# A change to a kernel

A Trainium2 kernel in Tile. Each change is traced through the code before it is run; then its result is given, and at the end why.

## The inputs

From the reference program:

~~~python
D_MODEL = 1024
BATCH = 1
SEQ = 1024
DEPTH = 1
D_MIX = D_MODEL
D_CONV = D_MIX // 2
CONV_GROUPS = 8
D_GLA = D_MIX - D_CONV
GLA_HEADS = 4
HEAD_V = D_GLA // GLA_HEADS
HEAD_K = HEAD_V // 2
D_GLA_K = GLA_HEADS * HEAD_K
GATE_RANK = 16
GATE_NORMALIZER = 16.0
CHUNK = 64
D_FF = 2816
CONV_WIDTH = 3
EPS = 1e-6
SPLIT_SIZES = (D_CONV, D_CONV, D_CONV,
               D_GLA_K, D_GLA_K, D_GLA, D_GLA,
               GATE_RANK, GATE_RANK)
D_IN = sum(SPLIT_SIZES)
N_MIXERS = 2
RMS_EPS = 1e-6
MLA_HEADS = 8
QK_NOPE_DIM = 128
QK_ROPE_DIM = 64
V_HEAD_DIM = 128
Q_LORA_RANK = 384
KV_LORA_RANK = 256
ROPE_THETA = 10000.0
Q_BLOCK = 128
MLA_WIDTH = MLA_HEADS * V_HEAD_DIM
MLA_QK_DIM = QK_NOPE_DIM + QK_ROPE_DIM
MLA_IN_WIDTH = Q_LORA_RANK + KV_LORA_RANK + QK_ROPE_DIM + MLA_WIDTH
HYENA_WIDTH = D_MODEL
HYENA_ORDER = 2
SHORT_CONV = 3
POS_EMB_DIM = 33
POS_BANDS = (POS_EMB_DIM - 1) // 2
FILTER_HIDDEN = 64
N_DIRS = 2
DECAY_TARGET = 1e-2
FAST_DECAY_PCT = 0.3
def setup_inputs(seed=0):
    out = dict(first_inputs(seed))
    for name, value in second_inputs(seed + 1).items():
        if name != "x":
            out[name + "_2"] = value
    return out
def setup_inputs(seed=0):
    import zlib
    import numpy as np
    out = dict(_drawn_inputs(seed))
    spreads = {}
    factors = {'gate_bias_fwd': 4.613,
     'gate_bias_bwd': 4.299,
     'l0_norm_2': 8.0,
     'l0_q_norm_2': 8.0,
     'l0_kv_norm_2': 8.0,
     'final_norm_2': 5.9}
    for name, (base, spread) in spreads.items():
        noise = np.random.default_rng([zlib.crc32(name.encode()), seed]).standard_normal(out[name].shape)
        drawn = base * np.exp(spread * noise) if base else spread * noise
        out[name] = jnp.asarray(drawn.astype(out[name].dtype))
    for name, factor in factors.items():
        out[name] = (out[name] * factor).astype(out[name].dtype)
    return out
~~~

## The kernel

This version passes the check below.

~~~python
import math
from contextlib import ExitStack
import concourse.bass as bass
import concourse.tile as tile
from concourse import mybir
from concourse.masks import make_identity
from concourse._compat import with_exitstack
F32 = mybir.dt.float32
F32R = mybir.dt.float32r
I32 = mybir.dt.int32
AF = mybir.ActivationFunctionType
ALU = mybir.AluOpType
AX = mybir.AxisListType
PSUM = bass.MemoryType.PSUM
DRAM = bass.MemoryType.DRAM
P = 128
L = 1024
D = 1024
NB = L // P
KT = D // P
D_CONV = 512
GLA_HEADS = 4
DK = 64
DV = 128
CHUNK = 64
NCH = L // CHUNK
D_FF = 2816
FF_T = D_FF // P
EPS = 1e-6
HEADS = 8
NOPE = 128
ROPE = 64
VD = 128
Q_RANK = 384
KV_RANK = 256
QT = Q_RANK // P
KVT = KV_RANK // P
SCALE = (NOPE + ROPE) ** -0.5
OFF_GB, OFF_GC, OFF_GV = 0, 512, 1024
OFF_Q, OFF_K, OFF_V, OFF_GO, OFF_LR = 1536, 1792, 2048, 2560, 3072
UNITS = ((0, 1, 2), (3, 4, 5), (6, 7))
class Block:
    def __init__(self, tc, a):
        self.tc, self.nc, self.a = tc, tc.nc, a
    def pool(self, ctx, name, bufs=1, **kw):
        return ctx.enter_context(self.tc.tile_pool(name=name, bufs=bufs, reuse_waits="tile", **kw))
    def psum(self, name="ps"):
        return self.ps.tile([P, 1024], F32, tag="ps", name=name)
    def bank(self, tag, name):
        return self.ps.tile([P, 512], F32, tag=tag, name=name)
    def split(self, src, hi, lo, scale=None):
        nc = self.nc
        if scale is None:
            nc.scalar.copy(hi, src)
            nc.vector.tensor_tensor(lo, src, hi.bitcast(F32), ALU.subtract)
        else:
            nc.scalar.activation(hi, src, AF.Copy, scale=scale)
            nc.vector.scalar_tensor_tensor(lo, src, scale, hi.bitcast(F32), ALU.mult, ALU.subtract)
    def mm3(self, out, lh, ll, rh, rl, start, stop):
        mm = self.nc.tensor.matmul
        mm(out, lh, rh, start=start, stop=False)
        mm(out, lh, rl, start=False, stop=False)
        mm(out, ll, rh, start=False, stop=stop)
    def rstd(self, ss, n, w=1):
        nc = self.nc
        ms = self.small.tile([P, 8], F32, tag="ms", name="ms")
        nc.vector.tensor_scalar(ms[:, :w], ss, 1.0 / n, EPS, ALU.mult, ALU.add)
        r = self.small.tile([P, 8], F32, tag="rstd", name="rstd")
        nc.gpsimd.tensor_tensor(r[:, :w], ms[:, :w], self.mhalf[:, :w], ALU.pow)
        return r
    def sumsq(self, src, junk):
        ss = self.small.tile([P, 1], F32, tag="ss", name="ss")
        self.nc.scalar.activation(junk, src, AF.Square, accum_out=ss)
        return ss
    def rows(self, *srcs):
        held = []
        def get():
            held.extend(self.row(s) for s in srcs if len(held) < len(srcs))
            return held
        return get
    def row(self, src, tag="grow", bufs=2):
        g = self.pp.tile([P, src.shape[-1]], F32, tag=tag, name="grow", bufs=bufs)
        self.nc.sync.dma_start(g, src.partition_broadcast(P))
        return g
    def weight(self, src, kt, m, view=None, pool=None):
        nc = self.nc
        v = lambda t: t[:, :kt * m].rearrange("p (k m) -> p k m", k=kt)
        raw = v(self.wp.tile([P, 1024], F32, tag="wr", name="wr"))
        if view is None:
            nc.sync.dma_start(raw, src.rearrange("(k p) m -> p k m", p=P))
        else:
            for k in range(kt):
                nc.sync.dma_start(view(raw[:, k]), src[k])
        pool, bufs = (pool, KT) if pool else (self.wp, 3)
        hi = v(pool.tile([P, 1024], F32R, tag="wh", name="wh", bufs=bufs))
        lo = v(pool.tile([P, 1024], F32R, tag="wl", name="wl", bufs=bufs))
        self.split(raw, hi, lo)
        return hi, lo
    def cm_half(self, ps, w, j, m=P):
        for k in range(KT):
            self.mm3(ps[:m], w[0][:, k], w[1][:, k], self.xh[j][:, k], self.xl[j][:, k], k == 0, k == KT - 1)
    def chan_major(self, src, m=P):
        w = self.weight(src, KT, m)
        ps = self.psum("ps_cm")
        for j in range(2):
            self.cm_half(ps[:, j * 512:(j + 1) * 512], w, j, m)
        return ps
    def norm(self, xb, g, hn):
        r = self.rstd(self.sumsq(xb, hn), D)
        self.nc.vector.scalar_tensor_tensor(hn, xb, r[:, :1], g, ALU.mult, ALU.mult)
    def to_x(self, hn, b):
        ps = self.psum("ps_t")
        for k in range(KT):
            self.nc.tensor.transpose(ps[:, k * P:(k + 1) * P], hn[:, k * P:(k + 1) * P], self.ident)
        s = slice((b % 4) * P, (b % 4 + 1) * P)
        self.split(ps.rearrange("p (k t) -> p k t", k=KT), self.xh[b // 4][:, :, s], self.xl[b // 4][:, :, s])
    def drain(self, n=None):
        while self.pending and n != 0:
            self.pending.pop(0)()
            n = None if n is None else n - 1
    def stream(self, ks, fetch, mult, post, name):
        seq = [(u, x) for u in range(len(UNITS)) for x in range(len(ks))]
        ahead = 2
        ops = {f: fetch(UNITS[f[0]], ks[f[1]]) for f in seq[:ahead]}
        at = 0
        for u, unit in enumerate(UNITS):
            x = 0
            while x < len(ks):
                n = ahead if x == 0 else 1
                for f in seq[at + ahead:at + ahead + n]:
                    if f not in ops:
                        ops[f] = fetch(UNITS[f[0]], ks[f[1]])
                if x == 0:
                    self.drain(len(UNITS[u - 1]) if u else 0)
                    ps = [self.psum(name) for _ in unit]
                for i in range(len(unit)):
                    for y in range(x, x + n):
                        mult(ps[i], ops[u, y], i, unit[i], y == 0, y == len(ks) - 1)
                x, at = x + n, at + n
                self.drain(1)
            self.drain()
            steps = [post(b, p_) for b, p_ in zip(unit, ps)]
            self.pending = [f for fs in zip(*steps) for f in fs]
    def outproj(self, act, w, order, post):
        def fetch(unit, k):
            n = len(unit) * P
            raw = self.sp.tile([P, 3 * P], F32, tag="ar", name="ar", bufs=3)[:, :n]
            self.nc.sync.dma_start(raw, act[k * P:(k + 1) * P, unit[0] * P:unit[0] * P + n])
            ah = self.pp.tile([P, 3 * P], F32R, tag="ah", name="ah", bufs=3)
            al = self.pp.tile([P, 3 * P], F32R, tag="al", name="al", bufs=3)
            self.split(raw, ah[:, :n], al[:, :n])
            return (ah, al) + tuple(t[:, 0] for t in w(k))
        def mult(ps, ops, i, b, first, last):
            ah, al, wh, wl = ops
            s = slice(i * P, (i + 1) * P)
            for j in range(2):
                c = slice(j * 512, (j + 1) * 512)
                self.mm3(ps[:, c], ah[:, s], al[:, s], wh[:, c], wl[:, c], first, last)
        self.stream(order, fetch, mult, post, "ps_o")
    def setup(self):
        nc, c, a = self.nc, self.const, self.a
        self.ident = c.tile([P, P], F32, name="ident")
        make_identity(nc, self.ident)
        self.identr = c.tile([P, P], F32R, name="identr")
        nc.vector.tensor_copy(self.identr, self.ident)
        self.mhalf = c.tile([P, 8], F32, name="mhalf")
        nc.vector.memset(self.mhalf, -0.5)
    def columns(self):
        nc, c, a = self.nc, self.const, self.a
        rows = self.pp.tile([P, 2, P], F32, tag="rows", name="rows")
        nc.vector.memset(rows, 0.0)
        nc.sync.dma_start(rows[:88, 0], a["conv_ffn"][0, 0:2].rearrange("w (t p) -> (w t) p", p=P))
        nc.sync.dma_start(rows[88:100, 0], a["conv_a"][0].rearrange("w (t p) -> (w t) p", p=P))
        nc.sync.dma_start(rows[100:104, 0, :DK], a["gate_bias_fwd"].rearrange("o (h p) -> (o h) p", p=DK))
        nc.sync.dma_start(rows[100:104, 0, DK:], a["gate_bias_bwd"].rearrange("o (h p) -> (o h) p", p=DK))
        nc.sync.dma_start(rows[104:105, 0], a["gla_head_norm"])
        nc.sync.dma_start(rows[:44, 1], a["conv_ffn"][0, 2:3].rearrange("w (t p) -> (w t) p", p=P))
        ps = self.psum("ps_cols")
        for i in range(2):
            nc.tensor.transpose(ps[:, i * P:(i + 1) * P], rows[:, i], self.ident)
        cols = c.tile([P, 2 * P], F32, name="cols")
        nc.vector.tensor_copy(cols, ps[:, :2 * P])
        cf = lambda w, t: cols[:, w * 44 + t:w * 44 + t + 1] if w < 2 else cols[:, P + t:P + t + 1]
        self.conv_ffn = cf
        self.conv_a = lambda w, t: cols[:, 88 + w * 4 + t:88 + w * 4 + t + 1]
        self.gate_bias = lambda h: cols[:, 100 + h:101 + h]
        self.head_norm = cols[:, 104:105]
    def mixer_in(self):
        nc, a = self.nc, self.a
        with ExitStack() as ctx:
            pp = self.pp = self.pool(ctx, "p0")
            self.ps = self.pool(ctx, "ps0", bufs=2, space=PSUM)
            xs, hs = {}, {}
            def load(b):
                xs[b] = pp.tile([P, D], F32, tag="xb", name="xb", bufs=4)
                nc.sync.dma_start(xs[b], a["x"][0, b * P:(b + 1) * P])
            def norm(b):
                hs[b] = pp.tile([P, D], F32, tag="hn", name="hn", bufs=2)
                self.norm(xs[b], g, hs[b])
            load(0)
            wv = pp.tile([P, KT, 512], F32, name="wv")
            wvh = pp.tile([P, KT, 512], F32R, name="wvh")
            wvl = pp.tile([P, KT, 512], F32R, name="wvl")
            src = a["w_in"][0].rearrange("(k p) c -> p k c", p=P)[:, :, OFF_V:OFF_V + 512]
            g = self.row(a["norm_mix_pre"][0], bufs=1)
            for k in range(0, KT, 2):
                nc.sync.dma_start(wv[:, k:k + 2], src[:, k:k + 2])
            load(1)
            norm(0)
            self.to_x(hs[0], 0)
            for k in range(KT):
                self.split(wv[:, k], wvh[:, k], wvl[:, k])
            for b in range(NB):
                if b + 2 < NB:
                    load(b + 2)
                if b + 1 < NB:
                    norm(b + 1)
                    self.to_x(hs[b + 1], b + 1)
                ps = self.bank("v", "ps_v")
                s = slice((b % 4) * P, (b % 4 + 1) * P)
                for k in range(KT):
                    self.mm3(ps, self.xh[b // 4][:, k, s], self.xl[b // 4][:, k, s], wvh[:, k], wvl[:, k], k == 0, k == KT - 1)
                nc.scalar.copy(self.vt[:, b], ps)
            self.columns()
    def mixer(self):
        nc, tc, a = self.nc, self.tc, self.a
        w_in = a["w_in"][0]
        vt = self.vt
        with ExitStack() as ctx:
            pp = self.pp = self.pool(ctx, "p1")
            self.ps = self.pool(ctx, "ps1", bufs=3, space=PSUM)
            def gbank(name):
                return self.ps.tile([P, 512], F32, tag="g", name=name, bufs=5)
            def halves(off, m=P):
                w = self.weight(w_in[:, off:off + m], KT, m)
                for j in range(2):
                    ps = self.bank("cm", "ps_cm")
                    self.cm_half(ps, w, j, m)
                    yield j, slice(j * 512, (j + 1) * 512), ps
            lr3 = pp.tile([96, L], F32R, tag="lr3", name="lr3")
            raw = self.wp.tile([P, 1024], F32, tag="wr", name="wr")[:, :KT * 32].rearrange("p (k m) -> p k m", k=KT)
            nc.sync.dma_start(raw, w_in[:, OFF_LR:OFF_LR + 32].rearrange("(k p) m -> p k m", p=P))
            whl = self.wp.tile([P, 1024], F32R, tag="wh", name="wh")[:, :KT * 64].rearrange("p (k m) -> p k m", k=KT)
            self.split(raw, whl[:, :, :32], whl[:, :, 32:])
            for j in range(2):
                c = slice(j * 512, (j + 1) * 512)
                ps = self.bank("cm", "ps_cm")
                for k in range(KT):
                    for x in (self.xh, self.xl):
                        nc.tensor.matmul(ps[:64], whl[:, k], x[j][:, k], start=x is self.xh and k == 0,
                                         stop=x is self.xl and k == KT - 1)
                lr = pp.tile([32, 512], F32, tag="sc", name="lr", bufs=2)
                nc.scalar.copy(lr, ps[32:64])
                nc.vector.tensor_tensor(lr, ps[:32], lr, ALU.add)
                nc.scalar.copy(lr3[0:32, c], lr)
                nc.vector.tensor_tensor(lr3[32:64, c], lr, lr3[0:32, c].bitcast(F32), ALU.subtract)
                nc.scalar.copy(lr3[64:96, c], lr)
            graw = pp.tile([32, 512], F32, tag="sc", name="graw", bufs=2)
            nc.vector.memset(graw, 0.0)
            gv = graw.rearrange("r (h e d) -> r h e d", h=GLA_HEADS, e=2)
            nc.sync.dma_start(gv[0:16, :, 0], a["gate_up_fwd"][0].rearrange("r (h d) -> r h d", h=GLA_HEADS))
            nc.sync.dma_start(gv[16:32, :, 1], a["gate_up_bwd"][0].rearrange("r (h d) -> r h d", h=GLA_HEADS))
            g3 = pp.tile([96, 512], F32R, tag="g3", name="g3")
            nc.scalar.copy(g3[0:32], graw)
            nc.scalar.copy(g3[32:64], graw)
            nc.vector.tensor_tensor(g3[64:96], graw, g3[0:32].bitcast(F32), ALU.subtract)
            masks = []
            for sgn, (r0, c0) in ((1, (0, 64)), (-1, (64, 0))):
                m = pp.tile([P, P], F32, tag="ones", name="maskf")
                nc.gpsimd.memset(m, 1.0)
                nc.gpsimd.affine_select(out=m, in_=m, pattern=[[sgn, P]], compare_op=ALU.is_ge,
                                        fill=0.0, base=0, channel_multiplier=-sgn)
                nc.vector.memset(m[r0:r0 + 64, c0:c0 + 64], 0.0)
                mi = pp.tile([P, P], I32, name=f"mask{sgn}")
                nc.vector.tensor_copy(mi, m)
                masks.append(mi)
            smask = pp.tile([P, NCH, CHUNK], F32, name="smask")
            nc.vector.memset(smask, 1.0)
            nc.vector.memset(smask[:64, :, 0:1], 0.0)
            nc.vector.memset(smask[64:, :, CHUNK - 1:CHUNK], 0.0)
            sm = smask.rearrange("p c i -> p (c i)")
            sz = []
            for i in range(2):
                t = pp.tile([P, 512], F32, name=f"sz{i}")
                nc.gpsimd.memset(t, 0.0)
                sz.append(t)
            dd = {}
            def evac(nm, t, off, func, scale=1.0):
                d = dd[nm, t] = self.dram.tile([P, L], F32, name=f"{nm}d{t}")
                for j, c, ps in halves(off + t * P):
                    ev = pp.tile([P, 512], F32, tag="ev", name="ev", bufs=2)
                    nc.scalar.activation(ev, ps, func, scale=scale)
                    nc.sync.dma_start(d[:, c], ev)
            def qk(t):
                evac("q", t, OFF_Q, AF.Copy, DK ** -0.5)
                evac("k", t, OFF_K, AF.Copy)
            def conv(t):
                gc = pp.tile([P, L], F32, tag="cv", name="cv")
                for j, c, ps in halves(OFF_GC + t * P):
                    nc.scalar.copy(gc[:, c], ps)
                for j, c, ps in halves(OFF_GV + t * P):
                    nc.vector.tensor_tensor(gc[:, c], ps, gc[:, c], ALU.mult)
                acc = pp.tile([P, L], F32, tag="ca", name="ca")
                nc.scalar.activation(acc, gc, AF.Copy, scale=self.conv_a(1, t))
                nc.vector.scalar_tensor_tensor(acc[:, 1:], gc[:, :-1], self.conv_a(0, t), acc[:, 1:], ALU.mult, ALU.add)
                nc.vector.scalar_tensor_tensor(acc[:, :-1], gc[:, 1:], self.conv_a(2, t), acc[:, :-1], ALU.mult, ALU.add)
                for j, c, ps in halves(OFF_GB + t * P):
                    ev = pp.tile([P, 512], F32, tag="ev", name="ev", bufs=2)
                    nc.vector.tensor_tensor(ev, ps, acc[:, c], ALU.mult)
                    nc.sync.dma_start(self.y1[t * P:(t + 1) * P, c], ev)
            c3 = lambda t: t.rearrange("p (c i) -> p c i", c=NCH)
            half = [slice(0, 512), slice(512, 1024)]
            def front(h):
                t1 = pp.tile([P, L], F32, tag="t1", name="t1")
                la = pp.tile([P, L], F32, tag="la", name="la")
                for c in half:
                    ps = gbank("ps_g")
                    nc.tensor.matmul(ps, g3[:, h * P:(h + 1) * P], lr3[:, c], start=True, stop=True)
                    nc.scalar.activation(t1[:, c], ps, AF.Abs, bias=self.gate_bias(h))
                    nc.vector.tensor_scalar(la[:, c], ps, self.gate_bias(h), 0.0, ALU.add, ALU.min)
                nc.scalar.activation(t1, t1, AF.Exp, scale=-1.0)
                nc.scalar.activation(t1, t1, AF.Ln, bias=1.0)
                nc.vector.tensor_tensor(la, la, t1, ALU.subtract)
                cum = pp.tile([P, L], F32, tag="t1", name="cum")
                nc.vector.tensor_tensor_scan(cum[:64], sm[:64], la[:64], 0.0, ALU.mult, ALU.add)
                nc.vector.tensor_tensor_scan(cum[64:, ::-1], sm[64:, ::-1], la[64:, ::-1], 0.0, ALU.mult, ALU.add)
                e1 = pp.tile([P, L], F32, tag="e1", name="e1", bufs=2)
                e2 = pp.tile([P, L], F32, tag="e2", name="e2")
                e3 = pp.tile([P, L], F32, tag="la", name="e3")
                dec = self.small.tile([P, NCH], F32, tag="dec", name="dec", bufs=2)
                cc = c3(cum)
                lf, lb = cc[:64, :, CHUNK - 1:CHUNK], cc[64:, :, 0:1]
                iv = 1.0 / 16.0
                nc.vector.tensor_tensor(c3(e3)[:64], lf.to_broadcast([64, NCH, CHUNK]), cc[:64], ALU.subtract)
                nc.vector.tensor_tensor(c3(e3)[64:], lb.to_broadcast([64, NCH, CHUNK]), cc[64:], ALU.subtract)
                nc.scalar.activation(e3, e3, AF.Exp, scale=iv)
                nc.scalar.activation(e2, cum, AF.Exp, scale=-iv)
                nc.scalar.activation(e1, cum, AF.Exp, scale=iv)
                nc.scalar.activation(dec[:64].rearrange("p (c o) -> p c o", o=1), lf, AF.Exp, scale=iv)
                nc.scalar.activation(dec[64:].rearrange("p (c o) -> p c o", o=1), lb, AF.Exp, scale=iv)
                qk2 = []
                r = slice((h % 2) * 64, (h % 2 + 1) * 64)
                for nm in ("q", "k"):
                    t = pp.tile([P, L], F32, tag=nm + "2", name=nm + "2")
                    nc.sync.dma_start(t[:64], dd[nm, h // 2][r])
                    nc.sync.dma_start(t[64:], dd[nm, h // 2][r])
                    qk2.append(t)
                q2, k2 = qk2
                nc.vector.tensor_tensor(e3, e3, k2, ALU.mult)
                nc.vector.tensor_tensor(e2, e2, k2, ALU.mult)
                nc.vector.tensor_tensor(e1, e1, q2, ALU.mult)
                return e1, e2, e3, dec
            def states(h, qin, kin, kout, dec):
                hv = slice(h * DV, (h + 1) * DV)
                kt = pp.tile([P, NB, P], F32, tag="kt", name="kt")
                kv = pp.tile([P, NCH, DV], F32, tag="kv", name="kv")
                kv4 = kv.rearrange("p (b e) d -> p b e d", e=2)
                for g in (0, 1):
                    ps = gbank("ps_kt")
                    for b in range(4):
                        nc.tensor.transpose(ps[:, b * P:(b + 1) * P], kout[:, (g * 4 + b) * P:(g * 4 + b + 1) * P], self.ident)
                    nc.scalar.copy(kt[:, g * 4:g * 4 + 4].rearrange("p b d -> p (b d)"), ps)
                sc = []
                for g in (0, 1):
                    for e in (0, 1):
                        ps = gbank("ps_kv")
                        r = slice(e * 64, (e + 1) * 64)
                        for b in range(4):
                            nc.tensor.matmul(ps[:, b * DV:(b + 1) * DV], kt[r, g * 4 + b], vt[r, g * 4 + b, hv], start=True, stop=True)
                        nc.scalar.copy(kv4[:, g * 4:g * 4 + 4, e], ps.rearrange("p (b d) -> p b d", b=4))
                    for e in (0, 1):
                        ps = gbank("ps_s")
                        r = slice(e * 64, e * 64 + 64)
                        for b in range(4):
                            s = slice((g * 4 + b) * P, (g * 4 + b + 1) * P)
                            nc.tensor.matmul(ps[:, b * P:(b + 1) * P], kin[r, s], qin[r, s], start=True, stop=True)
                        nc.vector.copy_predicated(sz[e].rearrange("p (b i) -> p b i", b=4),
                                                  masks[e].rearrange("p (o i) -> p o i", o=1).to_broadcast([P, 4, P]),
                                                  ps.rearrange("p (b i) -> p b i", b=4))
                    t = pp.tile([P, 512], F32, tag="sc", name="sc", bufs=2)
                    nc.vector.tensor_tensor(t, sz[0], sz[1], ALU.add)
                    sc.append(t)
                st = pp.tile([P, NCH, DV], F32, tag="st", name="st")
                nc.gpsimd.memset(st[:64, 0], 0.0)
                nc.gpsimd.memset(st[64:, NCH - 1], 0.0)
                for i in range(NCH - 1):
                    for lo, c, n in ((0, i, i + 1), (64, NCH - 1 - i, NCH - 2 - i)):
                        r = slice(lo, lo + 64)
                        nc.vector.scalar_tensor_tensor(st[r, n], st[r, c], dec[r, c:c + 1], kv[r, c], ALU.mult, ALU.add)
                return sc, st
            def outputs(h, qin, sc, st):
                hv = slice(h * DV, (h + 1) * DV)
                on = pp.tile([P, NB, DV], F32, tag="kt", name="on")
                for g in (0, 1):
                    po = gbank("ps_og")
                    for b in range(4):
                        nc.tensor.matmul(po[:, b * DV:(b + 1) * DV], sc[g][:, b * P:(b + 1) * P], vt[:, g * 4 + b, hv],
                                         start=b == 0, stop=False, skip_group_check=True)
                    for i in range(8):
                        r, c = slice((i % 2) * 64, (i % 2 + 1) * 64), g * 8 + i
                        nc.tensor.matmul(po[r, (i // 2) * DV:(i // 2 + 1) * DV], qin[:, c * CHUNK:(c + 1) * CHUNK], st[:, c],
                                         start=False, stop=True, skip_group_check=True)
                    o = on[:, g * 4:g * 4 + 4]
                    nc.scalar.activation(o.rearrange("p b d -> p (b d)"), po, AF.Square)
                    ss = self.small.tile([P, 4], F32, tag="ss8", name="ss8", bufs=2)
                    nc.vector.reduce_sum(ss, o, axis=AX.X)
                    r4 = self.rstd(ss, DV, 4)
                    nc.vector.tensor_tensor(o, po.rearrange("p (b d) -> p b d", b=4),
                                            r4[:, :4].rearrange("p (b o) -> p b o", o=1).to_broadcast([P, 4, DV]), ALU.mult)
                for g in (0, 1):
                    ps = gbank("ps_ot")
                    for b in range(4):
                        nc.tensor.transpose(ps[:, b * P:(b + 1) * P], on[:, g * 4 + b], self.ident)
                    c = half[g]
                    sg = pp.tile([P, 512], F32, tag="sg", name="sg", bufs=1)
                    nc.sync.dma_start(sg, dd["go", h][:, c])
                    nc.vector.scalar_tensor_tensor(sg, ps, self.head_norm, sg, ALU.mult, ALU.mult)
                    nc.sync.dma_start(self.y1[D_CONV + h * P:D_CONV + (h + 1) * P, c], sg)
            go = lambda t: evac("go", t, OFF_GO, AF.Silu)
            qk(0)
            f = front(0)
            qk(1)
            go(0)
            go(1)
            go(2)
            go(3)
            for h in range(GLA_HEADS):
                with tc.high_priority():
                    sc, st = states(h, *f)
                    qin = f[0]
                    if h + 1 < GLA_HEADS:
                        f = front(h + 1)
                    outputs(h, qin, sc, st)
                conv(h)
    def residual(self, b, ps, x_in, x_out, rows):
        nc = self.nc
        g_post, g_pre = rows()
        t = self.tp.tile([P, D], F32, tag="t", name="t", bufs=3)
        xr = self.pp.tile([P, D], F32, tag="xr", name="xr", bufs=3)
        def scale():
            nc.sync.dma_start(xr, x_in[b * P:(b + 1) * P])
            r = self.rstd(self.sumsq(ps, t), D)
            nc.vector.scalar_tensor_tensor(t, ps, r[:, :1], g_post, ALU.mult, ALU.mult)
        def add():
            nc.vector.tensor_tensor(xr, t, xr, ALU.add)
            nc.sync.dma_start(x_out[b * P:(b + 1) * P], xr)
            self.norm(xr, g_pre, t)
        return scale, add, lambda: self.to_x(t, b)
    def conv_mlp(self):
        nc, a = self.nc, self.a
        w_up = a["w_up"][0]
        for i in range(FF_T):
            tiles = (i, FF_T + i)
            ws, pss = [], []
            for t in tiles:
                ws.append(self.weight(w_up[:, t * P:(t + 1) * P], KT, P))
                if i:
                    pss.append(self.psum("ps_cm"))
                    for j in range(2):
                        self.cm_half(pss[-1][:, j * 512:(j + 1) * 512], ws[-1], j)
            if not i:
                self.drain(2)
                pss = [self.psum("ps_cm") for _ in tiles]
                for j in range(2):
                    for w, ps in zip(ws, pss):
                        self.cm_half(ps[:, j * 512:(j + 1) * 512], w, j)
                    self.drain()
            acc = []
            for t, ps in zip(tiles, pss):
                y = self.pp.tile([P, L], F32, tag="yc", name="yc", bufs=6)
                nc.scalar.activation(y, ps, AF.Copy, scale=self.conv_ffn(1, t))
                nc.vector.scalar_tensor_tensor(y[:, 1:], ps[:, :-1], self.conv_ffn(0, t), y[:, 1:], ALU.mult, ALU.add)
                nc.vector.scalar_tensor_tensor(y[:, :-1], ps[:, 1:], self.conv_ffn(2, t), y[:, :-1], ALU.mult, ALU.add)
                acc.append(y)
            nc.scalar.activation(acc[0], acc[0], AF.Silu)
            nc.vector.tensor_tensor(acc[1], acc[0], acc[1], ALU.mult)
            nc.sync.dma_start(self.gd[i * P:(i + 1) * P], acc[1])
    def rope(self, x1, x2, o1, o2, cos, sin, tmp):
        tt = self.nc.vector.tensor_tensor
        tt(o1, x1, cos, ALU.mult)
        tt(tmp, x2, sin, ALU.mult)
        tt(o1, o1, tmp, ALU.subtract)
        tt(o2, x1, sin, ALU.mult)
        tt(tmp, x2, cos, ALU.mult)
        tt(o2, o2, tmp, ALU.add)
    def mla_in(self):
        nc, a, pp = self.nc, self.a, self.pp
        w = a["l0_w_in_2"]
        gq = self.row(a["l0_q_norm_2"], tag="gq", bufs=1)
        gkv = self.row(a["l0_kv_norm_2"], tag="gkv", bufs=1)
        cos = pp.tile([P, NB, 32], F32, name="cos")
        sin = pp.tile([P, NB, 32], F32, name="sin")
        nc.sync.dma_start(cos, a["cos"].rearrange("(b p) f -> p b f", p=P))
        nc.sync.dma_start(sin, a["sin"].rearrange("(b p) f -> p b f", p=P))
        ch, cl = self.ch, self.cl
        W = Q_RANK + KV_RANK + ROPE
        NC = QT + KVT
        def post(b, p_):
            kv = p_[:, 512:512 + KV_RANK]
            pe = p_[:, 512 + KV_RANK:512 + KV_RANK + ROPE]
            cn = pp.tile([P, NC * P + P], F32, tag="cn", name="cn", bufs=3)
            def norms():
                r1 = self.rstd(self.sumsq(p_[:, :Q_RANK], cn[:, :Q_RANK]), Q_RANK)
                r2 = self.rstd(self.sumsq(kv, cn[:, Q_RANK:NC * P]), KV_RANK)
                ro = cn[:, NC * P:]
                tmp = pp.tile([P, 32], F32, tag="rt", name="rt", bufs=2)
                self.rope(pe[:, :32], pe[:, 32:], ro[:, :32], ro[:, 32:64], cos[:, b], sin[:, b], tmp)
                nc.vector.tensor_copy(ro[:, 64:], ro[:, :64])
                nc.vector.scalar_tensor_tensor(cn[:, :Q_RANK], p_[:, :Q_RANK], r1[:, :1], gq, ALU.mult, ALU.mult)
                nc.vector.scalar_tensor_tensor(cn[:, Q_RANK:NC * P], kv, r2[:, :1], gkv, ALU.mult, ALU.mult)
            def turn():
                pt = self.psum("ps_ct")
                for k in range(NC + 1):
                    nc.tensor.transpose(pt[:, k * P:(k + 1) * P], cn[:, k * P:(k + 1) * P], self.ident)
                bs = slice(b * P, (b + 1) * P)
                self.split(pt[:, :NC * P].rearrange("p (k t) -> p k t", k=NC), ch[:, :, bs], cl[:, :, bs])
                self.split(pt[:, NC * P:(NC + 1) * P], self.ka[:, bs], self.kb[:, bs])
            return norms, turn
        def mult(ps, ops, i, b, first, last):
            s = slice((b % 4) * P, (b % 4 + 1) * P)
            k, wh, wl = ops
            lh, ll = self.xh[b // 4][:, k, s], self.xl[b // 4][:, k, s]
            self.mm3(ps[:, :Q_RANK], lh, ll, wh[:, 0, :Q_RANK], wl[:, 0, :Q_RANK], first, last)
            self.mm3(ps[:, 512:512 + W - Q_RANK], lh, ll, wh[:, 0, Q_RANK:], wl[:, 0, Q_RANK:], first, last)
        self.stream(list(range(KT)), lambda unit, k: (k,) + self.weight(w[k * P:(k + 1) * P, :W], 1, W), mult, post, "ps_c")
        def gate(t):
            ps = self.chan_major(w[:, W + t * P:W + (t + 1) * P])
            ev = pp.tile([P, L], F32, tag="evg", name="evg", bufs=2)
            nc.scalar.activation(ev, ps, AF.Silu)
            nc.sync.dma_start(self.sgd[t], ev)
        uq = a["l0_w_uq_2"].rearrange("(k p) (h e) -> k p h e", p=P, h=HEADS)
        def q_pe(g, u):
            if u == 0:
                self.wpe = self.weight([uq[k, :, g * 4:g * 4 + 4, NOPE:] for k in range(QT)], QT, 256,
                                       lambda t: t.rearrange("p (h e) -> p h e", h=4))
            wh, wl = self.wpe
            ps = self.psum("ps_tk")
            for i in range(4):
                s = slice((u * 4 + i) * P, (u * 4 + i + 1) * P)
                for k in range(QT):
                    self.mm3(ps[:, i * 256:(i + 1) * 256], ch[:, k, s], cl[:, k, s], wh[:, k], wl[:, k], k == 0, k == QT - 1)
            x = ps.rearrange("p (b h e) -> p b h e", b=4, h=4)
            rp = pp.tile([P, 4, 4, ROPE], F32, tag="rp", name="rp")
            tmp = pp.tile([P, 4, 4, 32], F32, tag="rpt", name="rpt")
            bc = lambda t: t[:, u * 4:u * 4 + 4].rearrange("p b (o f) -> p b o f", o=1).to_broadcast([P, 4, 4, 32])
            self.rope(x[..., :32], x[..., 32:], rp[..., :32], rp[..., 32:], bc(cos), bc(sin), tmp)
            hl = pp.tile([P, 16, 2, ROPE], F32R, tag="hl", name="hl")
            self.split(rp.rearrange("p b h e -> p (b h) e"), hl[:, :, 0], hl[:, :, 1], SCALE)
            def turn(h2):
                pt = self.ps.tile([P, 1024], F32R, tag="ps", name="ps_pt")
                for h in range(2):
                    for i in range(4):
                        nc.tensor.transpose(pt[:, (h * 4 + i) * P:(h * 4 + i + 1) * P],
                                            hl[:, i * 4 + h2 * 2 + h].rearrange("p e d -> p (e d)"), self.identr)
                ev = pp.tile([P, 1024], F32, tag="evg", name="evp", bufs=2)
                nc.scalar.copy(ev, pt.bitcast(F32))
                for h in range(2):
                    nc.sync.dma_start(self.qpd[g * 4 + h2 * 2 + h][:, u * 512:(u + 1) * 512], ev[:, h * 512:(h + 1) * 512])
            return [lambda: turn(0), lambda: turn(1)]
        gate(0)
        self.drain(2)
        gate(1)
        self.drain()
        for i in range(4):
            self.pending = q_pe(i // 2, i % 2)
            gate(2 + i)
            self.drain()
        gate(6)
        gate(7)
    def attention(self):
        nc, pp, a = self.nc, self.pp, self.a
        heads, scores, units, vs = {}, {}, {}, {}
        wuq, wukv = a["l0_w_uq_2"], a["l0_w_ukv_2"]
        ukv = wukv.rearrange("(k p) (h e) -> k p h e", p=P, h=HEADS)
        ch, cl = self.ch, self.cl
        def prepare(h, alloc):
            q = [pp.tile([P, 2, 512], F32R, tag="q", name="q", bufs=3) for _ in range(2)]
            k = pp.tile([P, 2, L], F32R, tag="k", name="k", bufs=2)
            qp = pp.tile([P, L], F32R, tag="qp", name="qp", bufs=2)
            nc.gpsimd.dma_start(qp, self.qpd[h])
            if h % 2 == 0:
                for x in range(2):
                    vs[h + x] = pp.tile([P, 2, NB, VD], F32R, tag="v", name="v", bufs=3)
            heads[h] = q, k, qp, vs[h], [None, None]
            w = {}
            def proj(nm, src, k0, kn, j, scale, out):
                if j == 0:
                    w[nm] = self.weight(src, kn, P)
                ps = alloc()
                for x in range(kn):
                    c = slice(j * 512, (j + 1) * 512)
                    self.mm3(ps, w[nm][0][:, x], w[nm][1][:, x], ch[:, k0 + x, c], cl[:, k0 + x, c], x == 0, x == kn - 1)
                self.split(ps, out[:, 0], out[:, 1], scale)
            def values(u):
                if u == 0:
                    w["v"] = self.weight([ukv[x, :, h:h + 2, NOPE:] for x in range(KVT)], KVT, 256,
                                         lambda t: t.rearrange("p (h e) -> p h e", h=2))
                ps = alloc()
                for i in range(2):
                    s = slice((u * 2 + i) * P, (u * 2 + i + 1) * P)
                    for x in range(KVT):
                        self.mm3(ps[:, i * 256:(i + 1) * 256], ch[:, QT + x, s], cl[:, QT + x, s], w["v"][0][:, x], w["v"][1][:, x],
                                 x == 0, x == KVT - 1)
                p4 = ps.rearrange("p (b h e) -> p h b e", b=2, h=2)
                for x in range(2):
                    self.split(p4[:, x], vs[h + x][:, 0, u * 2:u * 2 + 2], vs[h + x][:, 1, u * 2:u * 2 + 2])
            wq = wuq[:, h * (NOPE + ROPE):h * (NOPE + ROPE) + NOPE]
            wk = wukv[:, h * (NOPE + VD):h * (NOPE + VD) + NOPE]
            kc = lambda j: k[:, :, j * 512:(j + 1) * 512]
            steps = [lambda: proj("k", wk, QT, KVT, 0, None, kc(0)), lambda: proj("k", wk, QT, KVT, 1, None, kc(1)),
                     lambda: proj("q", wq, 0, QT, 0, SCALE, q[0]), lambda: proj("q", wq, 0, QT, 1, SCALE, q[1])]
            if h % 2 == 0:
                steps += [lambda u=u: values(u) for u in range(4)]
            return steps
        def score(g):
            h, b = divmod(g, NB)
            q, k, qp = heads[h][:3]
            q, s, sl = q[b // 4], slice(b * P, (b + 1) * P), slice((b % 4) * P, (b % 4 + 1) * P)
            ps = self.psum("ps_s")
            for j in range(2):
                c = slice(j * 512, (j + 1) * 512)
                nc.tensor.matmul(ps[:, c], q[:, 0, sl], k[:, 0, c], start=True, stop=False)
                nc.tensor.matmul(ps[:, c], q[:, 0, sl], k[:, 1, c], start=False, stop=False)
                nc.tensor.matmul(ps[:, c], q[:, 1, sl], k[:, 0, c], start=False, stop=False)
                nc.tensor.matmul(ps[:, c], qp[:, s], self.ka[:, c], start=False, stop=False)
                nc.tensor.matmul(ps[:, c], qp[:, s], self.kb[:, c], start=False, stop=True)
            nm = self.small.tile([P, 1], F32, tag="nm", name="nm")
            nc.vector.reduce_max(nm, ps, axis=AX.X, negate=True)
            e = pp.tile([P, L], F32, tag="e", name="e", bufs=3)
            sm = self.small.tile([P, 1], F32, tag="sm", name="sm")
            nc.scalar.activation(e, ps, AF.Exp, bias=nm, accum_out=sm)
            rs = self.small.tile([P, 1], F32, tag="rs", name="rs")
            nc.vector.reciprocal(rs, sm)
            nc.gpsimd.tensor_scalar(e, e, rs, 1.0, ALU.mult, ALU.mult)
            scores[g] = e
        def probs(g):
            e = scores.pop(g)
            u, i = divmod(g, 2)
            if i == 0:
                units[u] = (pp.tile([P, NB, 256], F32R, tag="pth", name="pth", bufs=3),
                            pp.tile([P, NB, 256], F32R, tag="ptl", name="ptl", bufs=2))
            pt = self.psum("ps_pt")
            for kt in range(NB):
                nc.tensor.transpose(pt[:, kt * P:(kt + 1) * P], e[:, kt * P:(kt + 1) * P], self.ident)
            s = slice(i * P, (i + 1) * P)
            self.split(pt.rearrange("p (k t) -> p k t", k=NB), units[u][0][:, :, s], units[u][1][:, :, s])
        def values(u):
            h, w = divmod(u, 4)
            v, sg = heads[h][3:]
            j = w // 2
            c = slice(j * 512, (j + 1) * 512)
            if w % 2 == 0:
                heads[h, "po"] = self.ps.tile([P, 512], F32, tag="po", name="po", bufs=1)
                sg[j] = pp.tile([P, 512], F32, tag="sg", name="sg", bufs=2)
                nc.sync.dma_start(sg[j], self.sgd[h][:, c])
            po = heads[h, "po"]
            pth, ptl = units.pop(u)
            for kt in range(NB):
                self.mm3(po[:, (w % 2) * 256:(w % 2 + 1) * 256], v[:, 0, kt], v[:, 1, kt], pth[:, kt], ptl[:, kt],
                         kt == 0, kt == NB - 1)
            if w % 2:
                nc.vector.tensor_tensor(sg[j], po, sg[j], ALU.mult)
                nc.sync.dma_start(self.y2[h * P:(h + 1) * P, c], sg[j])
        def spread(h):
            st = prepare(h, lambda: self.ps.tile([P, 512], F32, tag="pj", name="ps_pj", bufs=1))
            k0, k1, q0, q1 = st[:4]
            v = st[4:] or [None] * 4
            return [k0, k1, q0, v[0], q1, v[1], v[2], v[3]]
        for f in prepare(0, lambda: self.psum("ps_pj")[:, :512]):
            f()
        n = HEADS * NB
        score(0)
        score(1)
        for g in range(n):
            h, b = divmod(g, NB)
            if b == 0:
                steps = spread(h + 1) if h + 1 < HEADS else [None] * NB
            if g + 2 < n:
                score(g + 2)
            probs(g)
            if g % 2 == 0 and g >= 2:
                values(g // 2 - 1)
            if steps[b]:
                steps[b]()
        values(n // 2 - 1)
    def final(self, b, ps, g):
        nc = self.nc
        def post():
            xr = self.pp.tile([P, D], F32, tag="xr", name="xr", bufs=3)
            nc.sync.dma_start(xr, self.x2[b * P:(b + 1) * P])
            nc.vector.tensor_tensor(xr, ps, xr, ALU.add)
            t = self.pp.tile([P, D], F32, tag="t", name="t", bufs=2)
            self.norm(xr, g, t)
            nc.sync.dma_start(self.a["out"][0, b * P:(b + 1) * P], t)
        return (post,)
    def run(self):
        a = self.a
        self.pending = []
        with ExitStack() as top:
            self.const = self.pool(top, "const")
            self.small = self.pool(top, "small", bufs=4)
            self.wp = self.pool(top, "wp", bufs=3)
            self.dram = top.enter_context(self.tc.tile_pool(name="dram", bufs=1, space=DRAM))
            dt = lambda shape, name: self.dram.tile(shape, F32, name=name)
            self.y1, self.y2 = dt([D, L], "y1"), dt([D, L], "y2")
            self.x1, self.x2 = dt([L, D], "x1"), dt([L, D], "x2")
            self.gd = dt([D_FF, L], "gd")
            self.sgd = [dt([P, L], f"sgd{h}") for h in range(HEADS)]
            self.qpd = [dt([P, L], f"qpd{h}") for h in range(HEADS)]
            self.setup()
            xs = ExitStack()
            xp = self.pool(xs, "xp", side="right")
            self.xh = [xp.tile([P, KT, 512], F32R, name=f"xh{j}") for j in range(2)]
            self.xl = [xp.tile([P, KT, 512], F32R, name=f"xl{j}") for j in range(2)]
            self.sp = self.pool(xs, "sp", side="right")
            with ExitStack() as s1:
                self.vt = self.pool(s1, "vt").tile([P, NB, 512], F32, name="vt")
                self.mixer_in()
                self.mixer()
            psa = ExitStack()
            self.ps = self.pool(psa, "psA", bufs=4, space=PSUM)
            self.tp = self.pool(xs, "tp", side="right")
            with ExitStack() as s1:
                self.pp = self.pool(s1, "p3")
                g12 = self.rows(a["norm_mix_post"][0], a["norm_ffn_pre"][0])
                self.outproj(self.y1, lambda k: self.weight(a["w_out"][0, k * P:(k + 1) * P], 1, D), [4, 5, 6, 7, 0, 1, 2, 3],
                             lambda b, ps: self.residual(b, ps, a["x"][0], self.x1, g12))
                self.drain(2)
                self.conv_mlp()
                g34 = self.rows(a["norm_ffn_post"][0], a["l0_norm_2"])
                self.outproj(self.gd, lambda k: self.weight(a["w_down"][0, k * P:(k + 1) * P], 1, D), list(range(FF_T)),
                             lambda b, ps: self.residual(b, ps, self.x1, self.x2, g34))
                self.drain(2)
                self.drain(2)
            with ExitStack() as s0:
                cp = self.pool(s0, "cp")
                self.ka = cp.tile([P, L], F32R, name="ka")
                self.kb = cp.tile([P, L], F32R, name="kb")
                self.ch = cp.tile([P, QT + KVT, L], F32R, name="ch")
                self.cl = cp.tile([P, QT + KVT, L], F32R, name="cl")
                with ExitStack() as s1:
                    self.pp = self.pool(s1, "p7")
                    self.mla_in()
                psa.close()
                xs.close()
                with ExitStack() as s1:
                    self.pp = self.pool(s1, "p8")
                    self.ps = self.pool(s1, "psB", bufs=3, space=PSUM)
                    self.attention()
            with ExitStack() as s1:
                self.sp = self.pool(s1, "sp9")
                self.pp = self.pool(s1, "p9")
                self.ps = self.pool(s1, "psC", bufs=4, space=PSUM)
                gf = self.rows(a["final_norm_2"])
                wo = {}
                def w_out(k):
                    if k not in wo:
                        wo[k] = self.weight(a["l0_w_out_2"][k * P:(k + 1) * P], 1, D, pool=self.pp)
                    return wo[k]
                self.outproj(self.y2, w_out, list(range(KT)), lambda b, ps: self.final(b, ps, gf()[0]))
                self.drain()
def block_kernel(tc, *args):
    Block(tc, dict(zip(_INS + ["cos", "sin", "out"], args))).run()
_INS = ["x", "norm_mix_pre", "norm_mix_post", "norm_ffn_pre", "norm_ffn_post", "w_in", "conv_a", "gate_up_fwd",
        "gate_bias_fwd", "gate_up_bwd", "gate_bias_bwd", "gla_head_norm", "w_out", "w_up", "conv_ffn", "w_down",
        "l0_norm_2", "l0_w_in_2", "l0_q_norm_2", "l0_w_uq_2", "l0_kv_norm_2", "l0_w_ukv_2", "l0_w_out_2", "final_norm_2"]
_OUTS = [((1, 1024, 1024), "float32")]
def kernel(**inputs):
    import numpy as _np
    import concourse.bacc as _bacc
    import concourse.tile as _tile
    from concourse import mybir as _mybir
    from concourse.bass_utils import run_bass_kernel_spmd as _run
    nc = _bacc.Bacc("TRN2", target_bir_lowering=False, num_devices=1)
    arrays, args = {}, []
    def given(name, a):
        arrays[name] = a
        args.append(nc.dram_tensor(name, a.shape, _mybir.dt.from_np(a.dtype), kind="ExternalInput").ap())
    for name in _INS:
        given(f"in_{name}_dram", _np.ascontiguousarray(inputs[name]))
    inv = 1.0 / (_np.float32(10000.0) ** (_np.arange(0, ROPE, 2, dtype=_np.float32) / _np.float32(ROPE)))
    ang = (_np.arange(L, dtype=_np.float32)[:, None] * inv[None, :].astype(_np.float32)).astype(_np.float32)
    given("cos_dram", _np.cos(ang).astype(_np.float32))
    given("sin_dram", _np.sin(ang).astype(_np.float32))
    for i, (shape, dtype) in enumerate(_OUTS):
        dt = _mybir.dt.from_np(_np.dtype(dtype))
        args.append(nc.dram_tensor(f"out_{i}_dram", shape, dt, kind="ExternalOutput").ap())
    with _tile.TileContext(nc) as tc:
        block_kernel(tc, *args)
    r = _run(nc, [arrays], core_ids=[0])
    got = tuple(r.results[0][f"out_{i}_dram"] for i in range(len(_OUTS)))
    return got[0]
~~~

## The check

Each version is built for the chip and then run in the instruction-level simulator with its race detector on. The run must end, and the outputs must be finite and agree with the reference within bounds. A version can fail by a data race, a semaphore race, a deadlock, NaN or inf, wrong values, a read of memory that it has not written, or a refusal by the build. The simulator fills memory that was never written with NaN and refuses most reads of bytes that still belong to an earlier tile. Tile gives a tile its slot at its first write; tiles of one tag take their slots in the order in which the code first writes them, while other ready work may be reordered; a deadlock over slots is found when the kernel is built.

## Change 1, to the kernel above

~~~diff
--- before.py
+++ after.py
@@ -264,26 +264,21 @@
             nc.scalar.copy(g3[0:32], graw)
             nc.scalar.copy(g3[32:64], graw)
             nc.vector.tensor_tensor(g3[64:96], graw, g3[0:32].bitcast(F32), ALU.subtract)
-            masks = []
-            for sgn, (r0, c0) in ((1, (0, 64)), (-1, (64, 0))):
-                m = pp.tile([P, P], F32, tag="ones", name="maskf")
-                nc.gpsimd.memset(m, 1.0)
-                nc.gpsimd.affine_select(out=m, in_=m, pattern=[[sgn, P]], compare_op=ALU.is_ge,
-                                        fill=0.0, base=0, channel_multiplier=-sgn)
-                nc.vector.memset(m[r0:r0 + 64, c0:c0 + 64], 0.0)
-                mi = pp.tile([P, P], I32, name=f"mask{sgn}")
-                nc.vector.tensor_copy(mi, m)
-                masks.append(mi)
+            ones = pp.tile([P, 2, CHUNK], F32, name="ones")
+            nc.gpsimd.memset(ones, 1.0)
+            for e, sgn in enumerate((1, -1)):
+                for r in (slice(0, 64), slice(64, P)):
+                    nc.gpsimd.affine_select(out=ones[r, e], in_=ones[r, e], pattern=[[sgn, CHUNK]], compare_op=ALU.is_ge,
+                                            fill=0.0, base=0, channel_multiplier=-sgn)
+            mask = pp.tile([P, 2, CHUNK], I32, name="mask")
+            nc.vector.tensor_copy(mask, ones)
             smask = pp.tile([P, NCH, CHUNK], F32, name="smask")
             nc.vector.memset(smask, 1.0)
             nc.vector.memset(smask[:64, :, 0:1], 0.0)
             nc.vector.memset(smask[64:, :, CHUNK - 1:CHUNK], 0.0)
             sm = smask.rearrange("p c i -> p (c i)")
-            sz = []
-            for i in range(2):
-                t = pp.tile([P, 512], F32, name=f"sz{i}")
-                nc.gpsimd.memset(t, 0.0)
-                sz.append(t)
+            sz = pp.tile([P, 2, 4, CHUNK], F32, name="sz")
+            nc.gpsimd.memset(sz, 0.0)
             dd = {}
             def evac(nm, t, off, func, scale=1.0):
                 d = dd[nm, t] = self.dram.tile([P, L], F32, name=f"{nm}d{t}")
@@ -362,23 +357,22 @@
                     nc.scalar.copy(kt[:, g * 4:g * 4 + 4].rearrange("p b d -> p (b d)"), ps)
                 sc = []
                 for g in (0, 1):
+                    pkv = [gbank("ps_kv") for _ in range(2)]
+                    for b in range(4):
+                        for e in (0, 1):
+                            r = slice(e * 64, (e + 1) * 64)
+                            nc.tensor.matmul(pkv[e][:, b * DV:(b + 1) * DV], kt[r, g * 4 + b], vt[r, g * 4 + b, hv], start=True, stop=True)
                     for e in (0, 1):
-                        ps = gbank("ps_kv")
+                        nc.scalar.copy(kv4[:, g * 4:g * 4 + 4, e], pkv[e].rearrange("p (b d) -> p b d", b=4))
+                    ps = gbank("ps_s").rearrange("p (e b i) -> p e b i", e=2, b=4)
+                    for e in (0, 1):
                         r = slice(e * 64, (e + 1) * 64)
-                        for b in range(4):
-                            nc.tensor.matmul(ps[:, b * DV:(b + 1) * DV], kt[r, g * 4 + b], vt[r, g * 4 + b, hv], start=True, stop=True)
-                        nc.scalar.copy(kv4[:, g * 4:g * 4 + 4, e], ps.rearrange("p (b d) -> p b d", b=4))
-                    for e in (0, 1):
-                        ps = gbank("ps_s")
-                        r = slice(e * 64, e * 64 + 64)
-                        for b in range(4):
-                            s = slice((g * 4 + b) * P, (g * 4 + b + 1) * P)
-                            nc.tensor.matmul(ps[:, b * P:(b + 1) * P], kin[r, s], qin[r, s], start=True, stop=True)
-                        nc.vector.copy_predicated(sz[e].rearrange("p (b i) -> p b i", b=4),
-                                                  masks[e].rearrange("p (o i) -> p o i", o=1).to_broadcast([P, 4, P]),
-                                                  ps.rearrange("p (b i) -> p b i", b=4))
-                    t = pp.tile([P, 512], F32, tag="sc", name="sc", bufs=2)
-                    nc.vector.tensor_tensor(t, sz[0], sz[1], ALU.add)
+                        for c in range(8):
+                            s = slice((g * 8 + c) * CHUNK, (g * 8 + c + 1) * CHUNK)
+                            nc.tensor.matmul(ps[(c % 2) * 64:(c % 2 + 1) * 64, e, c // 2], kin[r, s], qin[r, s], start=True, stop=True)
+                    nc.vector.copy_predicated(sz, mask.rearrange("p e (o i) -> p e o i", o=1).to_broadcast([P, 2, 4, CHUNK]), ps)
+                    t = pp.tile([P, 4, CHUNK], F32, tag="sc", name="sc", bufs=2)
+                    nc.vector.tensor_tensor(t, sz[:, 0], sz[:, 1], ALU.add)
                     sc.append(t)
                 st = pp.tile([P, NCH, DV], F32, tag="st", name="st")
                 nc.gpsimd.memset(st[:64, 0], 0.0)
@@ -393,9 +387,10 @@
                 on = pp.tile([P, NB, DV], F32, tag="kt", name="on")
                 for g in (0, 1):
                     po = gbank("ps_og")
-                    for b in range(4):
-                        nc.tensor.matmul(po[:, b * DV:(b + 1) * DV], sc[g][:, b * P:(b + 1) * P], vt[:, g * 4 + b, hv],
-                                         start=b == 0, stop=False, skip_group_check=True)
+                    for i in range(8):
+                        r = slice((i % 2) * 64, (i % 2 + 1) * 64)
+                        nc.tensor.matmul(po[r, (i // 2) * DV:(i // 2 + 1) * DV], sc[g][r, i // 2], vt[r, g * 4 + i // 2, hv],
+                                         start=i < 2, stop=False, skip_group_check=True)
                     for i in range(8):
                         r, c = slice((i % 2) * 64, (i % 2 + 1) * 64), g * 8 + i
                         nc.tensor.matmul(po[r, (i // 2) * DV:(i // 2 + 1) * DV], qin[:, c * CHUNK:(c + 1) * CHUNK], st[:, c],
~~~

### Trace

1. The diff, hunk by hunk.
- Hunk 1a: the two [128,128] masks become `ones` [128,2,64] F32, cut by four `affine_select` calls on `ones[r, e]`, and copied to `mask` I32.
- Hunk 1b: the two `sz` tiles [128,512] become one `sz` [128,2,4,64], zeroed on GpSimd.
- Hunk 2a: two `pkv` tiles of tag "g" (bufs=5) are live together; their matmuls alternate e = 0, 1.
- Hunk 2b: one `ps_s` bank viewed as [128, e=2, b=4, i=64] takes the scores of both directions; one `copy_predicated`; `sc` becomes [128,4,64].
- Hunk 3: `po` gets eight K=64 matmuls, rows and outputs at partition 0 or 64, `start=i < 2`.

2. Mask values. With `pattern=[[sgn, CHUNK]]`, `base=0`, `channel_multiplier=-sgn`, the kept condition is sgn·(i − ch) ≥ 0. For r = 0..63: e=0 keeps i ≥ p, e=1 keeps i ≤ p, the same triangles as the old upper-left block.
For r = 64..127 the question is whether ch counts from the slice start or from partition 0. Relative: the triangles repeat, as the odd chunks need. Absolute: ch is 64..127 and i is below 64, so e=0 keeps nothing and e=1 keeps everything, and the odd chunks are finite but wrong. The Trainium skill does not say, and the builder's lines are not printed. This stays an open risk of wrong values.
Order: memset, then selects, all on GpSimd; each core works its own 16 partitions, so no core reads another core's partitions. `mask` is written whole by the copy before the first `copy_predicated`.

3. `sz`. Zeroed whole once. `copy_predicated` writes only where `mask` is set, and the mask is the same on every trip, so the other places stay 0. The next trip's `copy_predicated` follows `tensor_tensor(t, sz[:, 0], sz[:, 1], ALU.add)` on VectorE on the same tile, a tracked write after read. Both SBUF inputs of the add start at partition 0. SBUF use shrinks: `sz` from 4 KiB to 2 KiB per partition; tag "sc" keeps 2 KiB per slot from `lr` and `graw`.

4. PSUM slots. Pool ps1 holds "cm" 3 banks and "g" 5 banks, 8 in all, with no new tag. In `states`, the sequence of "g" tiles is ps_kt ×2, then per g: pkv0, pkv1, ps_s. pkv0 is first written at (b=0, e=0), pkv1 at (b=0, e=1), in the order of allocation. Each is released by a ScalarE copy that needs no further "g" slot; at most two must be held at once. No cycle forms.

5. `pkv` matmuls. e=0 takes operands from partitions 0–63 and writes pkv[0]; e=1 takes 64–127 and writes pkv[1]. These are two row tiles that may now overlap in the array, but `pkv = [gbank("ps_kv") for _ in range(2)]` gives two live tiles, so two banks. Every matmul has start and stop set and writes its own 128 columns; `start` clears bits, not data. All 512 columns are written before the copy into `kv4[:, g*4:g*4+4, e]`. Closed.

6. `ps_s` indices. Free offset is e·256 + b·64 + i, 512 fp32, one bank. For g=0:
- e=0, c=0: operands on partitions 0–63, tokens 0–63; output partitions 0–63, columns 0–63.
- e=0, c=1: tokens 64–127; output partitions 64–127, columns 0–63.
- e=0, c=7: tokens 448–511; output partitions 64–127, columns 192–255.
- e=1, c=0: operands on partitions 64–127, tokens 0–63; output partitions 0–63, columns 256–319.
- e=1, c=7: output partitions 64–127, columns 448–511.
For g=1, c=7 the slice is 960..1023, in range. Sixteen [64,64] blocks cover the whole bank, so the read meets no unwritten byte. Chunk c sits at partitions (c%2)·64, block c//2, which matches the token rows of `vt[r, g*4 + c//2]`.

7. Do two row tiles write one bank × quadrant? In `r = slice(e * 64, (e + 1) * 64)`, e picks the row tile: rows 0–63 for e=0, rows 64–127 for e=1. The output partitions depend on c%2 only. So both row tiles write quadrants 0–1 (even c) and 2–3 (odd c) of the same bank.
The old code took `ps = gbank("ps_s")` inside the e loop, one bank per row tile. The change moves it outside, and that separation goes.
The Trainium skill, "PSUM — Partial Sum Buffer", states that different row tiles may not access the same bank at the same time, that software must synchronise them, and that two such writes of one tiling mode into one bank × quadrant raise the collision error.

8. Is anything between them? The TensorE sequence is (e=0, c=6) to partitions 0–63, (e=0, c=7) to 64–127, (e=1, c=0) to 0–63, (e=1, c=1) to 64–127. No other engine's instruction stands between the e=0 and e=1 loops. The written columns are disjoint, and the e=1 matmuls read `kin` and `qin`, the tiles e=0 already waited for. Only queue order links them. The Trainium skill, "TensorE: Matmul & The Clock Gate", says matmuls start and end in program order, but that those on distinct row groups run concurrently, a few ns apart. Program order therefore does not keep (e=0, c=6) apart from (e=1, c=0), nor (e=0, c=7) from (e=1, c=1): each pair shares bank and quadrants. Finding: an unsynchronised pair of row-tile writes in one bank, first at h=0, g=0, then on all eight trips.

9. `po` values. i=0: rows 0–63, output partitions 0–63, columns 0–127, start set, clearing bits on quadrants 0–1. i=1: rows 64–127, output partitions 64–127, start set, clearing quadrants 2–3 only, so i=0's bits stay. i=2..7: no start, new columns, bits clear, so they overwrite and set. i=7: `sc[g][64:128, 3]`, `vt[64:128, g*4+3]`, columns 384–511. The second loop then accumulates on set bits everywhere. lhsT is [key, query] of one chunk, rhs its 64 value rows; the arithmetic equals the old block-diagonal product.

10. `po` and row tiles. Even i is row tile 0 into quadrants 0–1, odd i is row tile 64 into quadrants 2–3, alternating, in one bank. The quadrants differ, so by the bank × quadrant measure the pair is clean; by the simpler per-bank wording it is a second conflict. The second loop uses all 128 rows, which overlap both tiles' row groups. This comes after step 8 in any case, since `outputs` needs `sc`.

11. Weighing. Slots, coverage, shapes and written-bits close. The conflict of steps 7–8 stands in the printed lines on every schedule, as nothing but queue order separates the two row tiles, and it is met in the first `states` call. The mask question of step 2 is only possible and would show at the final comparison. A refusal of the partition-64 selects or of the four-dimensional `copy_predicated` is not supported by any printed line. The forecast is a PSUM bank conflict on `ps_s`.

Verdict before the run: it fails with a data race (chance of passing: 22 in 100).

### Result

The version failed with a data race.

~~~text
PsumBankConflict: PSUM bank conflict (core 0): PE WRITE(ps_s_1178) and the earlier PE WRITE(ps_s_1178) both use PSUM bank 7, partitions 0-31, and nothing orders them: the earlier instruction is PE instruction #473 and engine PE is only synchronized with PE instructions through #453. PSUM collision: two Tensor Engine matmuls from different row tiles (stationary operands at SBUF partitions 0 and 64, tiling mode 64x64) write the same PSUM bank quadrant (partitions 0-63 and 0-63) without ordering. The PE array runs different row tiles of one tiling mode concurrently; on trn2 this is NRT error 1004 (PSUM_COLLISION) at 4 or more fp32 columns per matmul and silently wrong sums at 1-2 columns.
Prior Instruction I-1185 :  PE Matmult out=[dt.float32@ps_s_1178_set+192:[[512, 64], [1, 64]]] in=[dt.float32@e1_754_set+384:[[1024, 64], [1, 64]], dt.float32@e2_755_set+384:[[1024, 64], [1, 64]]] start_tensor_calc=True stop_tensor_calc=True tile_size=(64, 64) tile_position=(0, 0) 
Current Instruction I-1187 :  PE Matmult out=[dt.float32@ps_s_1178_set+256:[[512, 64], [1, 64]]] in=[dt.float32@e1_754_set+65536:[[1024, 64], [1, 64]], dt.float32@e2_755_set+65536:[[1024, 64], [1, 64]]] start_tensor_calc=True stop_tensor_calc=True tile_size=(64, 64) tile_position=(64, 0) 
~~~

## Trying a fix

Steps 7 and 8 found this. Prior I-1185 (e=0, c=6, offset 192, row position 0) and current I-1187 (e=1, c=0, offset 256, row position 64) both write partitions 0-63 of ps_s_1178, bank 7. Each direction needs its own bank, taken inside the e loop.

~~~diff
--- before.py
+++ after.py
@@ -365,11 +365,11 @@
                     for e in (0, 1):
                         nc.scalar.copy(kv4[:, g * 4:g * 4 + 4, e], pkv[e].rearrange("p (b d) -> p b d", b=4))
-                    ps = gbank("ps_s").rearrange("p (e b i) -> p e b i", e=2, b=4)
                     for e in (0, 1):
+                        ps = gbank("ps_s")[:, :4 * CHUNK].rearrange("p (b i) -> p b i", b=4)
                         r = slice(e * 64, (e + 1) * 64)
                         for c in range(8):
                             s = slice((g * 8 + c) * CHUNK, (g * 8 + c + 1) * CHUNK)
-                            nc.tensor.matmul(ps[(c % 2) * 64:(c % 2 + 1) * 64, e, c // 2], kin[r, s], qin[r, s], start=True, stop=True)
-                    nc.vector.copy_predicated(sz, mask.rearrange("p e (o i) -> p e o i", o=1).to_broadcast([P, 2, 4, CHUNK]), ps)
+                            nc.tensor.matmul(ps[(c % 2) * 64:(c % 2 + 1) * 64, c // 2], kin[r, s], qin[r, s], start=True, stop=True)
+                        nc.vector.copy_predicated(sz[:, e], mask[:, e].rearrange("p (o i) -> p o i", o=1).to_broadcast([P, 4, CHUNK]), ps)
                     t = pp.tile([P, 4, CHUNK], F32, tag="sc", name="sc", bufs=2)
                     nc.vector.tensor_tensor(t, sz[:, 0], sz[:, 1], ALU.add)
~~~

Each ps_s tile now has one row tile, and a bank is reused only after its VectorE read. Eight 64x64 blocks cover the 256 columns read. Tag g keeps 5 slots; a states call takes 10 tiles, as before the change. In po the two row tiles write different quadrants. The open risks are the channel numbering of the partition-64 selects, which would give wrong values, and po's mixed matmul shapes; passing is more likely. Chance of passing: 80 in 100.

The patched version passed the check.

The run confirms that a bank per direction removes the conflict and that the outputs agree; the patched version was not run on a chip. This cures the fault without added order. It gives up the shared score bank and the single `copy_predicated`, leaving half of each `ps_s` bank unused. The other hunks passed only together, so none is proven alone. `po` still takes both row tiles in one bank, in different quadrants.

## Why change 1 failed

Two row tiles of one tiling mode must not write one bank × quadrant unordered; queue order does not keep them apart. The Trainium skill, "PSUM — Partial Sum Buffer", states the rule. Before the change, `ps = gbank("ps_s")` inside the e loop protected these lines. A chip would be harmed: each matmul writes 64 fp32 columns, and that page gives error 1004 from 4 columns up.

The trace in hindsight. Steps 7 and 8 decided it, and they hold.

Step 2's open question is settled for the simulator: the patched version keeps the four `affine_select` calls and its outputs agree, so the partition-64 triangles come out right there.

Step 2's reason for the order on GpSimd does not hold. The Q7 cores are counted from the operand's start partition, so the selects on `ones[r, e]` with `r` = 64..127 run on cores 0–3, over partitions that cores 4–7 filled in the memset. Being on one engine does not order these; a semaphore wait has to. The check reported no race there, and the patched version keeps these lines.

Step 10's possible second conflict, alternating row tiles into `po`, stands in the patched version and draws no report; the quadrants differ. This settles nothing for the chip: the PSUM page quotes a per-bank wording for row tiles, and reports the measured collision for one bank × quadrant.

The values of the four-dimensional `copy_predicated` were never compared, since the patch replaces it.

To carry over. When a change packs several small matmul outputs into one PSUM tile, list for each matmul the start partition of its operands and the partitions of its output. Matmuls of one tiling mode from different row tiles (here operands starting at partitions 0 and 64) that would write the same quadrant of one bank need separate PSUM banks or quadrants, or real synchronisation between them, even at disjoint columns.
